# A change to a kernel

A Trainium2 kernel in raw Bass. Each change is traced through the code before it is run; then its result is given, and at the end why.

## The inputs

From the reference program:

~~~python
D_MODEL = 1024
BATCH = 1
SEQ = 512
DEPTH = 2
CHUNK = 64
EPS = 1e-6
PLE_DIM = 256
D_FF = 2816
FFN_RES = 0.5
N_EVEN = (DEPTH + 1) // 2
N_ODD = DEPTH // 2
GLA_HEADS = 4
GLA_V = D_MODEL // 2
GLA_DV = GLA_V // GLA_HEADS
GLA_QK = GLA_V // 2
GLA_DK = GLA_QK // GLA_HEADS
GLA_RANK = 16
GLA_GATE_TEMP = 16.0
LRU_WIDTH = D_MODEL // 2
LRU_BLOCKS = 8
LRU_BW = LRU_WIDTH // LRU_BLOCKS
CONV_W = 4
LRU_C = 8.0
MIX0_SPLITS = [int(c) for c in np.cumsum([GLA_QK, GLA_QK, GLA_V, GLA_V, GLA_RANK, LRU_WIDTH])]
MIX0_COLS = 2 * GLA_QK + 2 * GLA_V + GLA_RANK + 2 * LRU_WIDTH
MIX0_OUT = GLA_V + LRU_WIDTH
HG_DK = 128
HG_HEADS = D_MODEL // HG_DK
HG_DV = 128
HG_K = HG_HEADS * HG_DK
HG_V = HG_HEADS * HG_DV
MIX1_SPLITS = [HG_K, 2 * HG_K, 2 * HG_K + HG_V]
MIX1_COLS = 2 * HG_K + 2 * HG_V
MLA_HEADS = 8
QK_NOPE_DIM = 64
QK_ROPE_DIM = 32
V_HEAD_DIM = 64
Q_LORA_RANK = 256
KV_LORA_RANK = 128
QK_HEAD_DIM = QK_NOPE_DIM + QK_ROPE_DIM
D_ATTN = MLA_HEADS * V_HEAD_DIM
def setup_inputs(seed=0):
    out = dict(first_inputs(seed))
    for name, value in second_inputs(seed + 1).items():
        if name != "x":
            out[name + "_2"] = value
    return out
def setup_inputs(seed=0):
    import zlib
    import numpy as np
    out = dict(_drawn_inputs(seed))
    spreads = {}
    factors = {'ple_norm': 4.833,
     'gla_gate_bias': 3.187,
     'gla_head_norm': 2.734,
     'lru_conv_b': 2.976,
     'lru_ba': 8.0,
     'lru_bx': 8.0,
     'hgrn_lb_logits': 8.0,
     'hgrn_head_norm': 2.746,
     'norm2_w_2': 2.731,
     'b_ada_2': 3.376,
     'q_a_norm_w_2': 8.0,
     'kv_a_norm_w_2': 8.0,
     'q_nope_norm_w_2': 8.0,
     'q_pe_norm_w_2': 8.0,
     'k_nope_norm_w_2': 8.0,
     'k_pe_norm_w_2': 8.0,
     'conv_b_2': 8.0,
     'd_skip_2': 3.068,
     'ssd_norm_w_2': 4.032}
    for name, (base, spread) in spreads.items():
        noise = np.random.default_rng([zlib.crc32(name.encode()), seed]).standard_normal(out[name].shape)
        drawn = base * np.exp(spread * noise) if base else spread * noise
        out[name] = __import__('jax').numpy.asarray(drawn.astype(out[name].dtype))
    for name, factor in factors.items():
        out[name] = (out[name] * factor).astype(out[name].dtype)
    return out
~~~

## The kernel

This version passes the check below. Parts that the changes do not touch are left out, as marked.

~~~python
import numpy as np
from contextlib import ExitStack
import concourse.bass as bass
from concourse import mybir
F32 = mybir.dt.float32
F32R = mybir.dt.float32r
I32 = mybir.dt.int32
ALU = mybir.AluOpType
ACT = mybir.ActivationFunctionType
AX = mybir.AxisListType
MUL, ADD, SUB, MAX, MIN = ALU.mult, ALU.add, ALU.subtract, ALU.max, ALU.min
D, S, NF, FT, EPS = 1024, 512, 2816, 22, 1e-6
RAW, SUBS = 3, 3
C128 = slice(0, 128)
# ... lines 15 to 29 left out
    def then_inc(self, sig, key, by=1):
        sig.count(key, by)
        self.engine.prev = (sig, key)
        if self.inst is not None:
            self.inst.then_inc(sig.sem, by)
class Engine:
    def __init__(self, e):
        self.e, self.seen, self.prev, self.side = e, {}, None, []
    def wait_ge(self, sig, key):
        if self.e is None:
            return
        v = sig.value[key]
        if self.seen.get(sig.sem.name, 0) < v:
            self.seen[sig.sem.name] = v
            self.e.wait_ge(sig.sem, v)
    def own(self):
        if self.prev is not None:
            self.wait_ge(*self.prev)
    def issue(self, fn):
        return Issued(self, None if self.e is None else fn(self.e))
    def dma(self, dst, src):
        return self.issue(lambda e: e.dma_start(dst, src))
# ... lines 52 to 61 left out
class Scalar(Engine):
    def f(self, out, in_, func, **kw):
        return self.issue(lambda e: e.activation(out, in_, func, **kw))
class Vector(Engine):
    def tt(self, out, a, b, op):
        return self.issue(lambda e: e.tensor_tensor(out, a, b, op))
    def ts(self, out, a, s1, op0, s2=None, op1=None):
        if op1 is None:
            return self.issue(lambda e: e.tensor_scalar(out, a, s1, None, op0))
        return self.issue(lambda e: e.tensor_scalar(out, a, s1, s2, op0, op1))
    def stt(self, out, a, s, b, op0, op1):
        return self.issue(lambda e: e.scalar_tensor_tensor(out=out, in0=a, scalar=s, in1=b, op0=op0, op1=op1))
    def copy(self, out, a):
        return self.issue(lambda e: e.tensor_copy(out, a))
    def recip(self, out, a):
        return self.issue(lambda e: e.reciprocal(out, a))
    def scan(self, out, m, a):
        return self.issue(lambda e: e.tensor_tensor_scan(out, m, a, 0.0, MUL, ADD))
    def rmin(self, out, a):
# ... lines 81 to 86 stand in the diff
        return self.issue(lambda e: e.affine_select(out=out, in_=out, compare_op=op, fill=fill, base=base,
                                                    pattern=pattern, channel_multiplier=mult))
class Tensor(Engine):
    def mm(self, out, l, r, start=True, stop=True):
        return self.issue(lambda e: e.matmul(out, l, r, start=start, stop=stop, skip_group_check=True))
    def tr(self, out, in_, ident):
        return self.issue(lambda e: e.transpose(out, in_, ident))
# ... lines 94 to 117 left out
def build(nc, I, out):
    with ExitStack() as ctx:
# ... lines 120 to 122 left out
        def sb(name, shape, dt=F32, alias=None):
            n = 4 * int(np.prod(shape[1:]))
            o = off[0] if alias is None else alias
            if alias is None:
                off[0] += n + (-n) % 32
            return place(name, shape, dt, o), o
        x, _ = sb("x", [128, 8, S])
        hh, o_h = sb("hh", [128, 8, S], F32R)
        hl, o_l = sb("hl", [128, 8, S], F32R)
        sp, _ = sb("sp", [128, 16, S], F32, o_h)
        ar, o_a = sb("ar", [128, 2 * FT, S])
        uh, _ = sb("uh", [128, FT, S], F32R, o_a)
        ul, _ = sb("ul", [128, FT, S], F32R, o_a + FT * S * 4)
        ch, _ = sb("ch", [128, 8, S], F32R, o_a)
        cl, _ = sb("cl", [128, 8, S], F32R, o_a + 8 * S * 4)
        raw = [sb(f"raw{i}", [128, 2048])[0] for i in range(RAW)]
        wh = [sb(f"wh{i}", [128, 1024], F32R)[0] for i in range(SUBS)]
        wl = [sb(f"wl{i}", [128, 1024], F32R)[0] for i in range(SUBS)]
        VT, _ = sb("VT", [128, 3 * 128])
# ... lines 142 to 148 stand in the diff
        R, _ = sb("R", [128, S])
        sq = [sb(f"sq{i}", [128, S])[0] for i in range(2)]
        acc, _ = sb("acc", [128, S])
# ... lines 152 to 158 stand in the diff
        assert off[0] <= nc.sbuf_top, (off[0], nc.sbuf_top)
        psum = [ctx.enter_context(nc.psum_tensor(f"ps{i}", [128, S], F32)) for i in range(8)]
        def A(i, n=1):
            return ar[:, i, :] if n == 1 else ar[:, i:i + n, :]
        c_act = small[:, 0:8]
        clam = small[:, 8:12]
# ... lines 165 to 186 left out
        formed = signal("pe_formed")
        hi_split, lo_split, ada_summed = signal("hi_split"), signal("lo_split"), signal("ada_summed")
        emptied = [Emptied(ctx.enter_context(nc.semaphore(f"emptied{i}"))) for i in range(8)]
        hi_part, squared, curved = signal("hi_part"), signal("squared"), signal("curved")
        lo_part, x_new, summed, worked = signal("lo_part"), signal("x_new"), signal("summed"), signal("worked")
# ... lines 192 to 213 left out
        ada_at, ada_due = [], {}
        def plan_ada(n):
            for _ in range(n):
# ... lines 217 to 220 left out
                order.append(("ada", i, n))
                tail[n] = (ada_summed, i)
                ada_at.append(n_mm[0])
                ada_due[max(n_mm[0] + 1, 5)] = i
# ... lines 225 to 235 left out
        for st in STAGES:
# ... lines 237 to 257 left out
            elif st[0] == "mix2":
                l = st[1]
                W = I['w_in_2'][l]
                for k in range(2):
                    r = slice(512 * k, 512 * k + 512)
# ... lines 263 to 278 left out
        def raw_view(n):
            kt, width, _ = chunks[n]
# ... lines 281 to 286 left out
        def slices(g, half):
            hi, lo, src = split_views(g)
            k = slice(4 * half, 4 * half + 4)
# ... lines 290 to 306 left out
        vec_at, vec_moves, vec_rows = {}, [], [0, 128, 256]
        def vec(name, tile, src=None, n=None, pieces=None):
            r = vec_rows[tile]
            p = r - 128 * tile
            vec_at[name] = r
# ... lines 312 to 328 left out
        vec("b_ada", 1, I['b_ada_2'].rearrange("l (t p) -> (l t) p", p=128), 96)
# ... lines 330 to 350 left out
        def col(name, i=0):
            return VT[:, vec_at[name] + i:vec_at[name] + i + 1]
        def cols(name, i, n):
            return VT[:, vec_at[name] + i:vec_at[name] + i + n]
# ... lines 355 to 357 left out
        def apart():
            for _ in range(4):
                yield 1
        bank_of = {}
        class Banks:
            def __init__(self, pe):
                self.pe, self.turn, self.held, self.kept = pe, 0, set(), {}
# ... lines 365 to 380 left out
        def ps(key):
            return psum[bank_of.get(key, 0)]
        def left(key):
            return emptied[bank_of.get(key, 0)]
        def left_of(key):
            return (left(key), key)
        def pe_program(e):
            pe = Tensor(e)
# ... lines 389 to 400 stand in the diff
                pe.wait_ge(lo_split, key)
                hi, lo, _ = split_views(g)
                return hi, lo
            def operand(key, k):
                pe.wait_ge(hi_part, (*key, k))
                pe.wait_ge(lo_part, (*key, k))
# ... lines 407 to 443 left out
            def by_token(s, name, first, key, w=512):
                bs = [banks.take((s, name, "tok", first, t), True) for t in range(4)]
                for q in range(4):
# ... lines 447 to 449 left out
                    for t, b in enumerate(bs):
                        r = slice(128 * t, 128 * t + 128)
# ... lines 452 to 468 left out
            def along(key, v, hold=False):
                b = banks.take(key, hold)
                for k in range(4):
                    done = pe.tr(b[:, 128 * k:128 * k + 128], v[:, k:k + 1].to_broadcast([128, 128]), ident[:, :])
                done.then_inc(formed, key)
            def token_means(s):
                if s[0] in DEFERRED:
                    b = banks.take(("tm", s))
                    pe.wait_ge(summed, (s, 7))
                    for k in range(4):
                        done = pe.tr(b[:, 128 * k:128 * k + 128], acc[:, 128 * k:128 * k + 128], ident[:, :])
# ... lines 480 to 484 left out
            def entered(s):
                bs = [banks.take((s, "T", "tok", 0, t), True) for t in range(4)]
                row = banks.take((s, "row"), True)
                for q in range(4):
# ... lines 489 to 491 left out
                    for t, b in enumerate(bs):
                        r = slice(128 * t, 128 * t + 128)
# ... lines 494 to 505 left out
                pe.mm(row[:, 0:424], one.to_broadcast([128, 128]), adab[:, 0:424]).then_inc(formed, (s, "row"))
# ... lines 507 to 509 left out
            def opened(s, names):
# ... lines 511 to 516 left out
                for k in range(8):
# ... lines 518 to 530 left out
                    if k == 3:
                        b = banks.take((s, "c"))
                        pe.wait_ge(worked, (s, "shift"))
                        pe.tr(b[:, 0:128], adab[:, 0:128], ident[:, :])
                        pe.tr(b[:, 128:256], adab[:, 128:256], ident[:, :]).then_inc(formed, (s, "c"))
            def enter(s):
# ... lines 537 to 539 left out
                if s[0] in DEFERRED:
                    if s[0] == "ple":
                        praw = ar[:, 24:26, :].rearrange("p a n -> p (a n)").rearrange("p (b c) -> p b c", b=4)
                        pe.wait_ge(misc_in, (s, "in"))
                        for c in range(2):
                            b = banks.take((s, "pt", c), freed=(lo_part, (s, "p", c)))
                            for j in range(4):
                                done = pe.tr(b[:, 128 * j:128 * j + 128], praw[:, j, 128 * c:128 * c + 128], ident[:, :])
# ... lines 548 to 571 left out
            def output():
                for t in range(8):
# ... lines 574 to 579 left out
                    for k in range(4):
                        done = pe.tr(b[:, 128 * k:128 * k + 128], x[:, t, 128 * k:128 * k + 128], ident[:, :])
# ... lines 582 to 616 left out
            def ple(s, nxt):
# ... lines 618 to 620 left out
                def project(t):
# ... lines 622 to 624 left out
                    for k in range(2):
                        operand((s, "p"), k)
                        r = slice(128 * t, 128 * t + 128)
                        done = pe.three(b[:, :], wh4[:, k, r], wl4[:, k, r], ch[:, k, :], cl[:, k, :], k == 0, k == 1)
                    done.then_inc(formed, (s, "pj", t))
                for k in range(8):
                    product(s, ("gate", k), hh, hl, (s, "h"))
                    for t in ADDED.get(k, ()):
# ... lines 633 to 649 left out
            def mix0(s, nxt):
# ... lines 651 to 659 left out
                def decay():
# ... lines 661 to 665 left out
                    for _ in range(6):
                        yield 1
                    for t in range(2):
                        b = banks.take((s, "kt", t))
                        pe.wait_ge(worked, (s, "kd"))
                        for k in range(4):
                            done = pe.tr(b[:, 128 * k:128 * k + 128], A(18 + t)[:, 128 * k:128 * k + 128], ident[:, :])
# ... lines 673 to 688 left out
                def states(j):
# ... lines 690 to 692 left out
                    for i in range(2):
                        for h, b in enumerate(bs):
                            r = slice(64 * h, 64 * h + 64)
# ... lines 696 to 698 left out
                def frames(j):
# ... lines 700 to 702 left out
                    for i in range(2):
                        for d in range(4 * j, 4 * j + 4):
                            h0 = 64 * (d % 2)
                            c = 256 * (d // 2 % 2) + 128 * i
                            for q, b in enumerate(bs):
                                r = slice(64 * q, 64 * q + 64)
# ... lines 709 to 712 left out
                def turn(hd):
                    b = banks.take((s, "tt", hd))
                    pe.wait_ge(*left_of((s, "o", 1, 1)))
                    for k in range(4):
                        done = pe.tr(b[:, 128 * k:128 * k + 128], A(22 + k)[:, 128 * hd:128 * hd + 128], ident[:, :])
# ... lines 718 to 746 left out
            def mix1(s, nxt):
# ... lines 748 to 750 left out
                def decay(g):
                    for _ in range(11):
# ... lines 753 to 760 left out
                for t in range(8):
                    product(s, ("q", t), hh, hl, h)
                    pe.finish(dec[t // 4])
                    for i in TURNED[t]:
                        b = banks.take((s, "kt", i))
                        pe.wait_ge(worked, (s, "kd", i))
                        for k in range(4):
                            done = pe.tr(b[:, 128 * k:128 * k + 128], A(24 + i)[:, 128 * k:128 * k + 128], ident[:, :])
                        done.then_inc(formed, (s, "kt", i))
                stt_buf = [[A(40), A(41)], [A(42), T3[0][:, :]]]
                def states(j):
                    for q in range(2):
# ... lines 773 to 775 left out
                        for i in range(4):
                            c = slice(512 * q + 128 * i, 512 * q + 128 * i + 128)
                            for h, b in enumerate(bs):
                                r = slice(64 * h, 64 * h + 64)
# ... lines 780 to 782 left out
                def frames(j):
                    pe.wait_ge(curved, (s, "q", 7))
                    for q in range(2):
                        b = banks.take((s, "o", j, q), hold=True)
                        pe.wait_ge(*left_of((s, "st", 2 * j + 1, q)))
                        for i in range(4):
                            r = slice(128 * i, 128 * i + 128)
# ... lines 790 to 796 left out
                def turn(*heads):
                    for hd in heads:
# ... lines 799 to 801 left out
                        for k in range(4):
                            r = slice(128 * (hd % 4), 128 * (hd % 4) + 128)
                            done = pe.tr(b[:, 128 * k:128 * k + 128], A(24 + 2 * k + hd // 4)[:, r], ident[:, :])
# ... lines 805 to 832 left out
            def mix2(s, nxt):
# ... lines 834 to 839 left out
                for c in (2, 0, 1):
                    b = banks.take((s, "tt", c), freed=(lo_part, (s, "a", c)))
                    pe.wait_ge(*left_of((s, "T", "tok", 0, 3)))
                    for k in range(4):
                        done = pe.tr(b[:, 128 * k:128 * k + 128], Tt[:, k, 128 * c:128 * c + 128], ident[:, :])
# ... lines 845 to 955 left out
                def states():
# ... lines 957 to 973 left out
                    pe.mm(b[:, 0:32], one.to_broadcast([128, 128]), sq[0][:, 0:32]).then_inc(formed, (s, "ends"))
                    def turned(t):
# ... lines 976 to 1087 left out
            def constants():
# ... lines 1089 to 1093 left out
                pe.tr(b[:, 256:384], V[:, 2, :], ident[:, :]).then_inc(formed, "vt12")
# ... lines 1095 to 1105 left out
            pe.wait_ge(curved, "ident")
# ... lines 1107 to 1118 left out
            pe.tr(b[:, 0:32], V[0:32, 0, :], ident[0:32, 0:32]).then_inc(formed, "vt0")
# ... lines 1120 to 1129 left out
        def act_program(e):
# ... lines 1131 to 1134 left out
            def step(g):
                while at[0] < len(mms) and at[0] <= g + 2:
                    i = at[0]
                    at[0] += 1
                    hi, _, src = split_views(i)
# ... lines 1140 to 1200 left out
            def modulated(s, sh, t):
# ... lines 1202 to 1209 left out
                act.f(hh[:, t, :], bufs[t % 4][:, :], ACT.Identity, bias=mod[:, o + t:o + t + 1]).then_inc(hi_part, (s, "h", t))
# ... lines 1211 to 1527 left out
            def mix2(s, nxt):
# ... lines 1529 to 1549 left out
                    act.f(ch[:, c, :], ps((s, "tt", c))[:, :], ACT.Copy, scale=scale).then_inc(hi_part, (s, "a", c))
# ... lines 1551 to 1571 left out
                def q_squared(sd):
                    for k in range(4):
                        act.wait_ge(*left_of((s, "qu", sd, k)))
                    c = slice(384 * sd, 384 * sd + 384)
                    act.f(Qs[:, :, c], Qt[:, :, c], ACT.Square).then_inc(squared, (s, "q", sd))
                def q_root(sd):
                    c = slice(48 * sd, 48 * sd + 48)
# ... lines 1579 to 1653 left out
                def states():
# ... lines 1655 to 1662 left out
                    def turned(t):
# ... lines 1664 to 1685 left out
                    turned(4)
                    turned(5)
# ... lines 1688 to 1729 left out
                for hd in range(10):
# ... lines 1731 to 1740 left out
                    for k in {7: (0, 1), 8: (2,)}.get(hd, ()):
# ... lines 1742 to 1748 left out
            def constants():
                act.wait_ge(left("vt12"), "vt12")
                act.f(c_act, cols("c", 0, 8), ACT.Silu).then_inc(curved, "c_act")
                yield from apart()
# ... lines 1753 to 1758 left out
                yield from apart()
# ... lines 1760 to 1762 left out
                yield from apart()
                yield from apart()
# ... lines 1765 to 1768 left out
                yield from apart()
                yield from apart()
                yield from apart()
# ... lines 1772 to 1776 left out
                yield from apart()
            act.wait_ge(pooled, "ident")
            act.f(identr[:, :], ident0, ACT.Copy).then_inc(curved, "ident")
# ... lines 1780 to 1786 left out
            def split(g, half):
                hi, _, src, key = slices(g, half)
# ... lines 1789 to 1816 left out
        def dve_program(e):
            dve = Vector(e)
            at = [0]
            begun = set()
            def shifted(g, some=None):
                s, first = shift_of[g]
                n, _, _, t0, tn = shape[g]
                w, rows, o = (256, some, 24) if s[0] == "ffn2" else (424, range(t0, t0 + tn), 0)
                src = raw_view(n)
                dve.wait_ge(raw_in[n % RAW], n)
                for t in rows:
# ... lines 1828 to 1834 stand in the diff
                            dve.wait_ge(formed, (("ffn2", 0), "c"))
                        dve.ts(adab[:, 0:w], src[:, t, 0:w], shift, MUL).then_inc(worked, (s, "shift", 0))
                    else:
                        dve.own()
# ... lines 1839 to 1851 stand in the diff
                        return
                    at[0] += 1
                    if o[0] == "mm":
                        hi, lo, src = split_views(o[1])
                        dve.wait_ge(hi_split, o[1])
                        dve.tt(lo, src, hi.bitcast(F32), SUB).then_inc(lo_split, o[1])
                    else:
                        _, i, n = o
# ... lines 1860 to 1872 stand in the diff
                    return
                step(g)
                dve.advance()
            def begin(s, names):
                for n in names:
                    step(G_of[(s, *names[0])])
                    begun.add(G_of[(s, *n)])
# ... lines 1880 to 1908 left out
            def after(nxt, t):
                if nxt is None:
                    return
                if nxt[0] in DEFERRED:
                    norm_tile(nxt, t)
                else:
                    gained(nxt, t)
# ... lines 1916 to 1922 stand in the diff
                at_sh = 48 * s[1] + 8 * sh
                def low(t):
                    dve.wait_ge(hi_part, (s, "h", t))
                    dve.stt(hl[:, t, :], bufs[t % 4][:, :], mod[:, at_sh + t:at_sh + t + 1], hh[:, t, :].bitcast(F32), ADD,
                            SUB).then_inc(lo_part, (s, "h", t))
                for t in range(8):
# ... lines 1929 to 1949 left out
            def token_roots(s):
                dve.wait_ge(formed, ("tm", s))
                if s[0] in DEFERRED:
                    dve.rsum(tk, ps(("tm", s))[:, :].rearrange(tok4, b=4)).then_inc(left(("tm", s)), ("tm", s))
                else:
                    dve.copy(tk, ps(("tm", s))[:, 0:4]).then_inc(left(("tm", s)), ("tm", s))
            def enter(s):
# ... lines 1957 to 1959 left out
                if s[0] in DEFERRED:
                    begin(s, names[:2])
                    if s[0] == "ple":
# ... lines 1963 to 1965 left out
                        for c in range(4):
                            r = slice(512 * c, 512 * c + 512)
# ... lines 1968 to 1988 left out
                dve.rsum(t8[4][:, 0:2], ps((s, "c"))[:, 0:256].rearrange("p (a n) -> p a n", a=2)).then_inc(left((s, "c")), (s, "c"))
# ... lines 1990 to 1993 left out
            def output():
                bufs = [T1[0], T1[1], T3[0], T3[1], sq[0], sq[1], acc, R]
                for t in range(8):
# ... lines 1997 to 2000 left out
                    if t % 2 == 0:
                        dve.wait_ge(formed, ("res", t))
                        dve.copy(bufs[t][:, :], ps(("res", t))[:, :]).then_inc(left(("res", t)), ("res", t))
# ... lines 2004 to 2007 left out
            def ffn(s, nxt):
# ... lines 2009 to 2035 left out
                for m in range(4):
                    for k0 in (0, 8, 16):
                        for a in range(2):
# ... lines 2039 to 2041 left out
                            if m == 3 and nxt and nxt[0] == "mix2":
                                for q in {(8, 1): (0,), (16, 0): (1, 2), (16, 1): (3,)}.get((k0, a), ()):
                                    shifted(G_of[(nxt, "T", q)])
                            if k0 == 16:
# ... lines 2046 to 2048 left out
                                f = 0.5 if s[0] == "ffn" else mod[:, 48 * s[1] + 40 + t:48 * s[1] + 41 + t]
# ... lines 2050 to 2074 left out
            def ple(s, nxt):
# ... lines 2076 to 2093 left out
                for k in range(8):
# ... lines 2095 to 2102 left out
                    for t in ADDED.get(k, ()):
                        add(t)
                    for t in ADDED.get(k, ()):
# ... lines 2106 to 2111 left out
                if nxt[0] == "final":
                    step(G_of[(to, "T", 0)])
                    dve.wait_ge(formed, ("tm2", nxt))
                    dve.copy(r2, ps(("tm2", nxt))[:, 0:4]).then_inc(left(("tm2", nxt)), ("tm2", nxt))
# ... lines 2116 to 2136 left out
            def shares(dst, n, p=32):
                return dve.copy(dst[p:p + 32, 0:8 * n].rearrange("p (c n) -> p c n", n=n),
                                ident[p:p + 32, p:p + 8].unsqueeze(2).to_broadcast([32, 8, n]))
# ... lines 2140 to 2150 left out
            def mix0(s, nxt):
# ... lines 2152 to 2161 left out
                def decay():
# ... lines 2163 to 2178 left out
                    for j in range(2):
                        cv = A(16 + j).rearrange("p (c n) -> p c n", n=64)
                        dve.wait_ge(worked, (s, "scan", 1))
                        dve.tt(A(j).rearrange("p (c n) -> p c n", n=64), cv[:, :, 63:64].to_broadcast([128, 8, 64]), cv,
# ... lines 2183 to 2236 left out
                def states(j):
                    for c in (2 * j, 2 * j + 1):
# ... lines 2239 to 2241 left out
                        if c == 0:
                            dve.copy(sts[:, 0, :], ps(k)[:, :]).then_inc(left(k), k)
                        else:
                            dve.wait_ge(*left_of((s, "st", c - 1)))
                            dve.wait_ge(curved, (s, "gc", 1))
                            for i in range(2):
                                r = slice(256 * i, 256 * i + 256)
                                o = dve.stt(sts[:, c, r], sts[:, c - 1, r], Gc[:, i, c:c + 1], ps(k)[:, r], MUL, ADD)
                                o.then_inc(*((left(k), k) if i else (worked, (*k, 0))))
                def frames(j):
                    for q in range(2):
                        c = slice(16 + 8 * j + 4 * q, 20 + 8 * j + 4 * q)
                        dve.wait_ge(squared, (s, "o", j, q))
                        dve.rsum(sm[:, c], sq[q][:, :].rearrange(tok4, b=4)).then_inc(worked, (s, "osum", j, q))
                    c = slice(16 + 8 * j, 24 + 8 * j)
                    dve.own()
                    dve.ts(sm[:, c], sm[:, c], 1 / 128, MUL, s2=EPS, op1=ADD).then_inc(worked, (s, "ov", j))
                def scaled(j):
                    dst = A(22 + 2 * j, 2).rearrange("p a (i q n) -> p a i q n", i=2, q=2)
                    for q in range(2):
# ... lines 2262 to 2264 left out
                        dve.tt(dst[:, :, :, q, :], ps(k)[:, :].rearrange("p (a i n) -> p a i n", a=2, i=2),
                               r.unsqueeze(3).to_broadcast([128, 2, 2, 128]), MUL).then_inc(left(k), k)
# ... lines 2267 to 2314 left out
            def mix1(s, nxt):
# ... lines 2316 to 2319 left out
                def decay(g):
                    ts = range(4 * g, 4 * g + 4)
                    z4, w4 = A(16 + 4 * g, 4), A(8 + 4 * g, 4)
                    for _ in range(4):
# ... lines 2324 to 2342 left out
                    for t in ts:
                        cv = A(16 + t).rearrange("p (c n) -> p c n", n=64)
                        dve.tt(A(8 + t).rearrange("p (c n) -> p c n", n=64), cv[:, :, 63:64].to_broadcast([128, 8, 64]),
# ... lines 2346 to 2360 left out
                for t in range(8):
# ... lines 2362 to 2367 left out
                    for i in TURNED[t]:
                        k = (s, "kt", i)
                        dve.wait_ge(formed, k)
                        dve.copy(kdt[:, :, 128 * i:128 * i + 128], ps(k)[:, :].rearrange("p (b n) -> p b n", b=4)).then_inc(left(k), k)
                stt_buf = [[A(40), A(41)], [A(42), T3[0][:, :]]]
                def states(j):
                    for c in (2 * j, 2 * j + 1):
                        new, old = stt_buf[c % 2], stt_buf[(c + 1) % 2]
                        for q in range(2):
                            k = (s, "st", c, q)
                            dve.wait_ge(formed, k)
                            if c == 0:
                                dve.copy(new[q], ps(k)[:, :]).then_inc(left(k), k)
# ... lines 2381 to 2385 left out
                            for i in range(4):
                                r = slice(128 * i, 128 * i + 128)
                                o = dve.stt(new[q][:, r], old[q][:, r], Gc[:, 4 * q + i, c:c + 1], ps(k)[:, r], MUL, ADD)
                                o.then_inc(*((left(k), k) if i == 3 else (worked, (*k, i))))
                def frames(j):
                    for q in range(2):
                        c = slice(8 * j + 4 * q, 8 * j + 4 * q + 4)
                        dve.wait_ge(squared, (s, "o", j, q))
                        dve.rsum(sm[:, c], T1[q][:, :].rearrange(tok4, b=4)).then_inc(worked, (s, "osum", j, q))
                    c = slice(8 * j, 8 * j + 8)
                    dve.own()
                    dve.ts(sm[:, c], sm[:, c], 1 / 128, MUL, s2=EPS, op1=ADD).then_inc(worked, (s, "om", j))
                def scaled(j):
                    for q in range(2):
                        k = (s, "o", j, q)
                        r = sm[:, 8 * j + 4 * q:8 * j + 4 * q + 4].unsqueeze(2).to_broadcast([128, 4, 128])
# ... lines 2402 to 2436 left out
            def mix2(s, nxt):
# ... lines 2438 to 2472 left out
                    dve.stt(cl[:, c, :], ps((s, "tt", c))[:, :], scale, ch[:, c, :].bitcast(F32), MUL, SUB).then_inc(lo_part, (s, "a", c))
                Ts = A(24, 4)
                dve.wait_ge(squared, (s, "T"))
                for i, (a, n) in enumerate(((0, 256), (256, 128), (384, 32))):
                    dve.rsum(st[:, 4 * i:4 * i + 4], Ts[:, :, a:a + n]).then_inc(worked, (s, "tsum") if i == 2 else (s, "tsum", i))
# ... lines 2478 to 2487 left out
                for k in range(4):
                    dve.wait_ge(formed, (s, "kn", k))
                    dve.copy(Kt[:, k, :], ps((s, "kn", k))[:, :]).then_inc(left((s, "kn", k)), (s, "kn", k))
# ... lines 2491 to 2499 left out
                def over(sd, i, e, n):
                    r = stats(ss, sd, i)
                    dve.own()
                    return dve.stt(r, r, 1 / n, e.unsqueeze(2).to_broadcast([128, 4, 4]), MUL, ADD)
                def sums(sd):
                    dve.wait_ge(squared, (s, "q", sd))
                    q = Qs.rearrange("p b (h n) -> p b h n", n=96)[:, :, 4 * sd:4 * sd + 4, :]
                    for i, (a, n) in ((1, (0, 64)), (2, (64, 32))):
                        dve.rsum(stats(ss, sd, i), q[:, :, :, a:a + n]).then_inc(worked, (s, "qsum", sd, i))
                    over(sd, 1, em[:, 0:4], 64).then_inc(worked, (s, "ss", sd, 1))
                    over(sd, 2, em[:, 0:4], 32).then_inc(worked, (s, "ss", sd))
                def normed(sd):
                    c = slice(48 * sd, 48 * sd + 48)
# ... lines 2513 to 2516 left out
                    CW, SW = (A(38)[:, a:a + 128].rearrange(tok4, b=4).unsqueeze(2).to_broadcast([128, 4, 4, 32]) for a in (256, 384))
                    dve.own()
                    dve.tt(pe, pe, stats(rs, sd, 2).unsqueeze(3).to_broadcast([128, 4, 4, 32]), MUL).then_inc(worked, (s, "qpn", sd))
# ... lines 2520 to 2528 left out
                def normed_nope(sd):
                    q, kn = by_head(Qt, 96, sd)[:, :, :, 0:64], by_head(Kt, 64, sd)
                    dve.wait_ge(worked, (s, "rs", sd))
                    dve.tt(q, q, stats(rs, sd, 1).unsqueeze(3).to_broadcast([128, 4, 4, 64]), MUL).then_inc(worked, (s, "qn", sd))
                    dve.tt(kn, kn, stats(rs, sd, 0).unsqueeze(3).to_broadcast([128, 4, 4, 64]), MUL).then_inc(worked, (s, "qkn", sd))
                dve.wait_ge(squared, (s, "k"))
                for sd in range(2):
                    dve.rsum(stats(ss, sd, 0), by_head(A(24, 4), 64, sd)).then_inc(worked, (s, "ksum") if sd else (s, "ksum", 0))
# ... lines 2537 to 2540 left out
                for k in range(4):
# ... lines 2542 to 2545 left out
                    dve.copy(Qt[:, k, 384:768], ps((s, "qu", 1, k))[:, 0:384]).then_inc(left((s, "qu", 1, k)), (s, "qu", 1, k))
# ... lines 2547 to 2557 left out
                def heads_turned(hd):
# ... lines 2559 to 2562 left out
                    dve.copy(Q[0:96, :], ps((s, "qt", hd))[0:96, :]).then_inc(left((s, "qt", hd)), (s, "qt", hd))
# ... lines 2564 to 2588 left out
                def states():
# ... lines 2590 to 2599 left out
                    def turned(t):
# ... lines 2601 to 2603 left out
                        dve.tt(o, ps(k)[:, :].rearrange("p (b h n) -> p b h n", b=4, h=2),
                               TKt[:, 0, :, 2 * t:2 * t + 2].unsqueeze(3).to_broadcast([128, 4, 2, 64]), MUL).then_inc(left(k), k)
                    def decayed(t):
                        heads4 = "p b (h n) -> p b h n"
                        c = slice(128 * t, 128 * t + 128)
                        dve.wait_ge(*left_of((s, "xt", t)))
                        dve.wait_ge(curved, (s, "de"))
                        dve.tt(xd4[:, :, c].rearrange(heads4, h=2), xt[:, :, c].rearrange(heads4, h=2),
                               de[:, :, 2 * t:2 * t + 2].unsqueeze(3).to_broadcast([128, 4, 2, 64]), MUL).then_inc(worked, (s, "xd", t))
                    def state(c):
                        k = (s, "sn", c)
                        if c == 0:
                            dve.wait_ge(formed, k)
                            dve.copy(PV[1], ps(k)[:, :]).then_inc(left(k), k)
# ... lines 2618 to 2620 left out
                        dve.tt(PV[c + 1].rearrange("p (h n) -> p h n", h=8), PV[c].rearrange("p (h n) -> p h n", h=8),
                               cd[:, c, :].unsqueeze(2).to_broadcast([128, 8, 64]), MUL).then_inc(worked, (s, "pv", c))
# ... lines 2623 to 2643 left out
                    def frame_sums(t, dst):
                        k = (s, "ystat", t)
                        dve.wait_ge(formed, (s, "ys", t))
                        dve.rsum(dst, ps(k)[:, :].rearrange(tok4, b=4)).then_inc(left(k), k)
                    dve.wait_ge(formed, (s, "dtk"))
                    dve.copy(T1[0][:, 0:64], ps((s, "dtk"))[:, 0:64]).then_inc(left((s, "dtk")), (s, "dtk"))
                    dve.wait_ge(formed, (s, "ends"))
                    dve.copy(al, ps((s, "ends"))[:, 0:32].rearrange("p (h b) -> p b h", b=4)).then_inc(left((s, "ends")), (s, "ends"))
                    dve.own()
                    dve.tt(de, TKt[:, 1], al, SUB).then_inc(worked, (s, "de"))
                    for c in range(3):
                        turned(c)
                    yield 1
                    turned(3)
# ... lines 2658 to 2660 left out
                    for g in range(2):
                        k = (s, "gm", g)
                        dve.wait_ge(formed, k)
                        dve.copy(Gm[g], ps(k)[:, :]).then_inc(left(k), k)
# ... lines 2665 to 2712 left out
                def between():
# ... lines 2714 to 2723 left out
                    if i == 4:
# ... lines 2725 to 2728 left out
                        dve.tt(cm[:, 0:32].rearrange("p (h b) -> p h b", b=4),
                               ad.rearrange(tok4, b=4)[:, :, 127].unsqueeze(1).to_broadcast([128, 8, 4]),
                               ident[:, 32:40].unsqueeze(2).to_broadcast([128, 8, 4]), MUL).then_inc(worked, (s, "ends"))
# ... lines 2732 to 2741 left out
                for hd in range(10):
# ... lines 2743 to 2753 left out
                    for k in {8: (0, 1), 9: (2,)}.get(hd, ()):
                        mixed(k)
                while next(ssd, 0):
                    pass
                for k in (4, 5, 3, 6, 7):
                    if k > 5:
                        scaled(k - 4)
                    mixed(k)
# ... lines 2762 to 2767 stand in the diff
                dve.own()
                dve.wait_ge(curved, "lam2")
                dve.stt(t8[3][:, 0:4], cols("lru_lambda", 0, 4), 0.0, t8[2][:, 0:4], MIN, SUB).then_inc(worked, "lam3")
                dve.own()
                dve.ts(clam, t8[3][:, 0:4], 8.0, MUL).then_inc(worked, "clam")
                yield from apart()
                l0, l1 = cols("hgrn_lb_logits", 0, 8), cols("hgrn_lb_logits", 8, 8)
                dve.own()
                dve.tt(t8[0], l0, l1, MAX).then_inc(worked, "lb max")
                dve.own()
                dve.tt(t8[1], l0, t8[0], SUB).then_inc(worked, "lb in0")
                dve.tt(t8[2], l1, t8[0], SUB).then_inc(worked, "lb in")
                yield from apart()
                dve.wait_ge(curved, "lb1")
# ... lines 2782 to 2793 left out
                yield from apart()
# ... lines 2795 to 2797 left out
                yield from apart()
                yield from apart()
                dve.wait_ge(formed, "skip")
                dve.copy(dskip, ps("skip")[:, 0:8]).then_inc(left("skip"), "skip")
# ... lines 2802 to 2808 left out
                dve.copy(pos, A(41)[:, 4:8].bitcast(I32)).then_inc(worked, "a0")
                dve.own()
                dve.tt(angle, pos.unsqueeze(2).to_broadcast([128, 4, 16]), rowv[:, 0:16].unsqueeze(1).to_broadcast([128, 4, 16]),
# ... lines 2812 to 2821 left out
                yield from apart()
                yield from apart()
                dve.wait_ge(curved, "half2")
                dve.ts(turns[:, 0, :, :], turns[:, 0, :, :], -2.0, MUL, s2=1.0, op1=ADD).then_inc(worked, "cos")
            def copied(t):
                dve.wait_ge(formed, ("xin", t))
                dve.copy(x[:, t, :], ps(("xin", t))[:, :]).then_inc(x_new, (None, t))
# ... lines 2829 to 2836 left out
            dve.copy(VT[:, 0:32], ps("vt0")[:, 0:32]).then_inc(left("vt0"), "vt0")
# ... lines 2838 to 2859 left out
        def pool_program(e):
            pool = Vector(e)
            n = [0]
            def then(inst, key=None):
                n[0] += 1
                inst.then_inc(pooled, ("op", n[0]) if key is None else key)
                pool.own()
            def chunk_mask(dst, w, key):
                then(pool.set(dst, 1.0))
                then(pool.set(dst.rearrange("p (c n) -> p c n", n=w)[:, :, 0:1], 0.0), key)
            def power(dst, src, w, key):
                then(pool.tt(dst, src, mhalf[:, 0:w] if w == 4 else mhalf[:, 0:1].to_broadcast([128, w]), ALU.pow), key)
            then(pool.set(ident0, 0.0))
# ... lines 2873 to 2880 stand in the diff
            then(pool.set(one, 1.0), "consts")
            vectors(pool, 1)
            vectors(pool, 2)
            def roots(s):
                if s is not None:
                    pool.wait_ge(*left_of(("tm", s)))
                    power(rtok, tk, 4, ("rtok", s))
# ... lines 2888 to 2902 left out
            def mix0(s, nxt):
                wbd = ar[:, 42:44, :].rearrange("p a (t n) -> p a t n", n=128)
                pool.wait_ge(used, end_of(BEFORE[s]))
                then(pool.set(ar[:, 42:44, :], 0.0))
# ... lines 2907 to 2925 left out
            def mix2(s, nxt):
                pool.wait_ge(used, end_of(BEFORE[s]) if BEFORE[s][0] != "final" else end_of(BEFORE[BEFORE[s]]))
                chunk_mask(sq[0][:, :], 128, (s, "mask"))
                then(pool.set(A(43), 0.0), (s, "cm"))
# ... lines 2930 to 2935 left out
                for i in range(2):
                    for j in range(2):
                        w = signed[:, 64 * i + 32 * j:64 * i + 32 * j + 32].unsqueeze(1).to_broadcast([128, 4, 32])
                        t4 = tables[i][j].rearrange(tok4, b=4)
                        for h in range(2):
                            c = slice(16 * h, 16 * h + 16)
                            then(pool.tt(t4[:, :, c], turns[:, j, :, :], w[:, :, c], MUL))
# ... lines 2943 to 2949 left out
                then(pool.tt(kn, pe4, scr[:, 32:36].unsqueeze(2).to_broadcast([128, 4, 32]), MUL))
                then(pool.tt(pe4, kn, CW, MUL))
                for h in range(2):
                    then(pool.tt(tk2[:, :, 16 * h:16 * h + 16], kn[:, :, 16 - 16 * h:32 - 16 * h], SW[:, :, 16 * h:16 * h + 16], MUL))
                then(pool.tt(pe4, pe4, tk2, ADD), (s, "kpe"))
# ... lines 2955 to 2963 left out
                then(pool.set(X3[:, :].bitcast(F32), 0.0), (s, "X3"))
# ... lines 2965 to 2979 left out
            for w, src in rows:
                pool.dma(rowv[:, at:at + w], src.to_broadcast([128, w])).then_inc(misc_in, ("row", at), 16)
# ... lines 2982 to 3019 left out
        everything = [*raw_in, *vec_in, *x_in, first_in, misc_in, stored, used, formed, hi_split, lo_split, ada_summed, *emptied,
# ... lines 3021 to 3031 left out
def kernel(**inputs):
    import concourse.bacc as _bacc
    from concourse.bass_utils import run_bass_kernel_spmd as _run
# ... lines 3035 to 3046 left out
~~~

## The check

Each version is built for the chip and then run in the instruction-level simulator with its race detector on. The run must end, and the outputs must be finite and agree with the reference within bounds. A version can fail by a data race, a semaphore race, a deadlock, NaN or inf, wrong values, a read of memory that it has not written, or a refusal by the build. The simulator fills memory that was never written with NaN and refuses most reads of bytes that still belong to an earlier tile.

## Change 1, to the kernel above

~~~diff
--- before.py
+++ after.py
@@ -81,6 +81,8 @@
         return self.issue(lambda e: e.tensor_reduce(out, a, AX.X, MIN))
     def rsum(self, out, a):
         return self.issue(lambda e: e.tensor_reduce(out, a, AX.X, ADD))
+    def turn_squares(self, out, a):
+        return self.issue(lambda e: e.transpose(out, a))
     def set(self, out, v):
         return self.issue(lambda e: e.memset(out, v))
     def select(self, out, pattern, base, mult, op, fill):
@@ -142,7 +144,7 @@
         identr, _ = sb("ident", [128, 128], F32R)
         ident = identr[:, :].bitcast(F32)
         ones, _ = sb("ones", [128, 128])
-        tri, _ = sb("tri", [128, 128])
+        quarter, _ = sb("quarter", [128, 128])
         above, _ = sb("above", [128, 128], F32R)
         turns, _ = sb("turns", [128, 2, 4, 16])
         rowv, _ = sb("rowv", [128, 144])
@@ -152,7 +154,8 @@
         T1 = [sb(f"T1{i}", [128, S])[0] for i in range(2)]
         X3, o_3 = sb("X3", [128, S], F32R)
         T3 = [sb("T30", [128, S], F32, o_3)[0], sb("T31", [128, S])[0]]
-        adab, _ = sb("ada", [128, 424])
+        adab, _ = sb("ada", [128, 512])
+        adaq, _ = sb("adaq", [128, 64])
         mod, _ = sb("mod", [128, 96])
         G, _ = sb("G", [128, 8])
         small, _ = sb("small", [128, 160])
@@ -389,12 +392,11 @@
             banks = Banks(pe)
             begun = set()
             def step(g):
-                if g in ada_due:
+                if ada_due.get(g, 0) % 8 == 7:
                     i = ada_due[g]
                     b = banks.take(("ada", i))
-                    pe.wait_ge(ada_summed, i)
-                    pe.tr(b[:, 0:128], adab[:, 0:128], ident[:, :])
-                    pe.tr(b[:, 128:256], adab[:, 128:256], ident[:, :]).then_inc(formed, ("ada", i))
+                    pe.wait_ge(worked, ("ada", i))
+                    pe.mm(b[:, 0:64], quarter[:, :], adaq[:, :]).then_inc(formed, ("ada", i))
             def weights(g, k=4):
                 key = (g, "low") if g < 2 and k < 4 else g
                 pe.wait_ge(hi_split, key)
@@ -1828,7 +1830,7 @@
                     k = first + t
                     shift = mod[:, 48 * s[1] + o + k:48 * s[1] + o + k + 1]
                     if k == 0:
-                        dve.wait_ge(worked, ("mod", 47))
+                        dve.wait_ge(*left_of(("ada", 47)))
                         if s[0] == "ffn2":
                             dve.wait_ge(formed, (("mix2", s[1]), "row"))
                         elif s[1]:
@@ -1839,13 +1841,15 @@
                         dve.stt(adab[:, 0:w], src[:, t, 0:w], shift, adab[:, 0:w], MUL,
                                 ADD).then_inc(worked, (s, "shift", k) if k < 7 else (s, "shift"))
             def step(g):
-                if g in ada_due:
+                if ada_due.get(g, 0) % 8 == 7:
                     i = ada_due[g]
-                    v = vec_at["b_ada"] + 2 * i
+                    v = vec_at["b_ada"] + 2 * i - 14
                     dve.wait_ge(formed, ("ada", i))
-                    dve.rsum(mod[:, 2 * i:2 * i + 2], ps(("ada", i))[:, 0:256].rearrange("p (a n) -> p a n", a=2)).then_inc(left(("ada", i)), ("ada", i))
-                    dve.own()
-                    dve.tt(mod[:, 2 * i:2 * i + 2], mod[:, 2 * i:2 * i + 2], VT[:, v:v + 2], ADD).then_inc(worked, ("mod", i))
+                    for q in range(4):
+                        p = slice(32 * q, 32 * q + 32)
+                        o = dve.tt(mod[p, 2 * i - 14:2 * i + 2], ps(("ada", i))[p, 0:64].rearrange("p (c q) -> p c q", q=4)[:, :, q],
+                                   VT[p, v:v + 16], ADD)
+                        o.then_inc(*((worked, ("mod", i, q)) if q < 3 else (left(("ada", i)), ("ada", i))))
                 while at[0] < len(order):
                     o = order[at[0]]
                     if (o[1] > g + 2) if o[0] == "mm" else (g < 2):
@@ -1860,13 +1864,18 @@
                         src = raw_view(n)
                         dve.wait_ge(raw_in[n % RAW], n)
                         dve.wait_ge(curved, "c_act")
-                        if i:
-                            dve.wait_ge(formed, ("ada", i - 1))
+                        dve.own()
                         dve.ts(adab[:, 0:256], src[:, 0, :], c_act[:, 0:1], MUL).then_inc(worked, ("ada", i, 0))
                         for t in range(1, 8):
                             dve.own()
                             dve.stt(adab[:, 0:256], src[:, t, :], c_act[:, t:t + 1], adab[:, 0:256], MUL,
                                     ADD).then_inc(*((worked, ("ada", i, t)) if t < 7 else (ada_summed, i)))
+                        dve.own()
+                        dve.turn_squares(adab[:, 256:512], adab[:, 0:256]).then_inc(worked, ("ada", i, "turned"))
+                        dve.own()
+                        if i % 8 == 0 and i:
+                            dve.wait_ge(formed, ("ada", i - 1))
+                        dve.rsum(adaq[:, 8 * (i % 8):8 * (i % 8) + 8], adab[:, 256:512].rearrange("p (b n) -> p b n", n=32)).then_inc(worked, ("ada", i))
             def product(s, *name):
                 g = G_of[(s, *name)]
                 if g in begun:
@@ -1916,7 +1925,7 @@
                 add_square(nxt, t)
             def gains(s, name, sc):
                 l = s[1]
-                dve.wait_ge(worked, ("mod", 47))
+                dve.wait_ge(*left_of(("ada", 47)))
                 return dve.stt(G[:, :], mod[:, 48 * l + 8 * sc:48 * l + 8 * sc + 8], 1.0, cols(name, 8 * l, 8), ADD, MUL)
             def modulated(s, sh, r, key=None):
                 bufs = [T1[0], T1[1], T3[0], T3[1]]
@@ -2762,6 +2771,11 @@
                 begin(s, [("out", 0), ("out", 1)])
                 out_product(s, nxt, lambda t: mod[:, 48 * l + 16 + t:48 * l + 17 + t], True)
             def constants():
+                for q in range(4):
+                    p = slice(32 * q, 32 * q + 32)
+                    dve.copy(quarter[p, :].rearrange("p (c n) -> p c n", n=32),
+                             ident[p, p].unsqueeze(1).to_broadcast([32, 4, 32])).then_inc(worked, ("quarter", q))
+                yield from apart()
                 dve.wait_ge(formed, "vt12")
                 dve.copy(VT[:, 32:384], ps("vt12")[:, 32:384]).then_inc(left("vt12"), "vt12")
                 yield from apart()
@@ -2873,8 +2887,6 @@
             then(pool.set(ar[:, 40, 0:384], 0.0), "v0")
             then(pool.select(ident0, [[-1, 128]], 0, 1, ALU.not_equal, 1.0), "ident")
             then(pool.set(ones[:, :], 1.0 / D))
-            then(pool.set(tri[:, :], 1.0))
-            then(pool.select(tri[:, :], [[1, 128]], 0, -1, ALU.is_ge, 0.0))
             then(pool.set(above0, 0.0))
             then(pool.select(above0, [[-1, 128]], 0, 1, ALU.is_ge, 1e30), "above")
             then(pool.set(mhalf, -0.5))
~~~

### Trace

1. The hunks in order.
 - Vector gains `turn_squares`, a VectorE transpose.
 - `tri` becomes `quarter` [128,128]. `adab` grows from 424 to 512 columns and `adaq` [128,64] is new: 88·4 + 64·4 = 608 bytes more per partition.
 - PE `step` acts only for i = 7, 15, …, 47, with one matmul `quarter` × `adaq` in place of two transposes.
 - The DVE shift and `gains` wait on the emptied semaphore of `("ada", 47)` instead of `("mod", 47)`.
 - DVE `step` evacuates 16 columns of `mod` in four quadrant adds.
 - The DVE ada branch drops the per-i wait on `formed`, then adds a transpose and a reduction.
 - DVE `constants` gets a new first section that writes `quarter`, followed by `yield from apart()`.
 - Pool loses the two `tri` instructions.

2. Space: 608 bytes of growth is small, and the total is not formed here.

3. Is the arithmetic right? The Trainium skill says the VectorE transpose works in independent 32×32 blocks. So `adab[32q+a, 256+32b+n]` = old `[32q+n, 32b+a]`. The sum over n leaves in `adaq[32q+a, b]` the quadrant sum of column 32b+a. The matmul with `quarter[32q+m, 32c+n]` = δ(m,n) sums over the four quadrants and repeats the result in each. For i = 7, column 8·i' + 4c + q' of quadrant q' is tile column 2i'+c. The view `"p (c q) -> p c q"` with q=4 picks 16 such columns and puts them in `mod[p, 0:16]`. For i = 47 it fills `mod[p, 80:96]`, and the bias starts at `b_ada + 80`. The values agree.

4. Are the operands legal? The matmul is fp32 with N = 64, 256 bytes of one bank. Each quadrant add has one PSUM input and one SBUF input, both starting at the quadrant of the output. The transpose has both dimensions divisible by 32. Nothing here is refused on the printed rules.

5. `adab` reuse. Trip i = 0: `ts` writes 0:256, the chain ends with `ada_summed`, `own()` precedes the transpose, and `own()` precedes the reduction. Trip i = 1: `dve.own()` waits for the previous DVE operation, so the transpose has read 0:256. PE no longer reads `adab` here, so dropping the `formed` wait is covered by that line.

6. `adaq` reuse. Trip i = 8 writes columns 0:8 that the matmul of ada 7 reads. `if i % 8 == 0 and i: dve.wait_ge(formed, ("ada", i - 1))` stands before the `rsum`. Trips 9 to 15 write columns 8 to 63 after it on the same queue. Trip 47 writes 56:64, and PE waits on `worked, ("ada", 47)`. The order holds both ways.

7. `mod` readers. The shift overwrites `adab[:, 0:424]`, including part of 256:512 that the reduction of ada 47 reads. The wait on the emptied entry of `("ada", 47)` follows the q = 3 add, which waited on `formed`, which waited on that reduction. That closes it. The changed bank rotation from fewer `banks.take` calls rests on lines left out.

8. Removed `tri`: no printed line uses it. The remaining pool keys `"ident"`, `"above"` and `"consts"` stay.

9. `quarter` reads `ident`, written by ACT under `curved, "ident"`. PE waits on that key before its `vt0` transpose, and DVE copies `ps("vt0")`. Assuming that `vt0` copy waits on `formed, "vt0"` (its wait line is left out), the order reaches DVE before the side program runs.

10. Does the new section delay anything that others wait for? Before the change the first stretch of DVE `constants` was `dve.wait_ge(formed, "vt12")` and the copy that increments `left("vt12")`. Now the first stretch writes `quarter`, and `apart()` yields four times. DVE `product` ends in `step(g)`, `dve.advance()`. If the side program moves on by one yield at a time, its first four advances stop inside `apart()`, and the copy of `vt12` is issued only at the fifth.

11. Who needs it earlier? ACT's `constants` is unchanged and begins with `act.wait_ge(left("vt12"), "vt12")`, before its first yield, then makes `c_act`. ACT therefore stops at its first advance until DVE's fifth. ACT's `step(g)` issues high splits only up to `g + 2`. If its first advance follows group 0, it has issued splits 0, 1 and 2. DVE `step(1)` handles group 3 and waits `dve.wait_ge(hi_split, 3)`. That split stands behind ACT's blocked wait. DVE has not made the fifth advance by then and cannot make it.

12. A second path to the same cycle: the ada branch waits `dve.wait_ge(curved, "c_act")` and is allowed from g = 2. The floor in `ada_due[max(n_mm[0] + 1, 5)]` suggests that the first ada is planned early. Were it met at `step(2)`, DVE would wait on `c_act`, ACT on `left("vt12")`, and DVE would not have made the fifth advance. In the old order the copy came with the first advance, which served both waits.

13. Could unseen lines break the cycle? The body of `advance` (among lines 52 to 61) and the start of the programs (2838 to 2859) are left out. Several advances before the first group, or one that takes more than one yield, would clear it. The printed structure, with sections spaced by `apart()` to match across engines, points to one yield per call. DVE's list moved by a whole spacing while ACT's did not.

14. Weighing. Arithmetic, buffer reuse and legality all close. The delayed copy of `vt12` is the one serious finding, independent of timing if each advance takes one yield. The forecast is a deadlock near the first groups, with ACT waiting for `vt12` to be emptied and DVE waiting for ACT before its delayed section. The doubt lies in how often the side programs advance.

Verdict before the run: it deadlocks (chance of passing: 34 in 100).

### Result

The version deadlocked.

~~~text
DeadlockException: Deadlock detected!
simulate(): machine quiescent with 7 timeline(s) still parked — deadlock:
  Core 0: ACT waits for DVE, DVE waits for ACT.
  Core 0: ACT is stuck at I-16999 (Activation, kernel.py:64): emptied4 (Sem122) is 0 and must be >= 1. DVE I-20258 (TensorCopy, kernel.py:75) would add 1, but comes 45 instructions after I-20175, where DVE is stuck; 91 more instructions would add to it.
  Core 0: DVE is stuck at I-20175 (EventSemaphore, just before kernel.py:70): curved (Sem128) is 6 and must be >= 7. ACT I-16999 (Activation, kernel.py:64) would add 1, but ACT is stuck at it; 288 more instructions would add to it.
  Core 0: PE is stuck at I-298 (EventSemaphore, just before kernel.py:93): hi_split (Sem115) is 6 and must be >= 7. ACT I-17002 (Activation, kernel.py:64) would add 1, but comes 2 instructions after I-16999, where ACT is stuck; 542 more instructions would add to it.
  Core 0: SP is stuck at I-25970 (DMACopy, kernel.py:51): ada_summed (Sem117) is 0 and must be >= 1. DVE I-20190 (TensorScalarPtr, kernel.py:73) would add 1, but comes 8 instructions after I-20175, where DVE is stuck; 47 more instructions would add to it.
  Core 0: PL is stuck at I-25708 (TensorTensor, kernel.py:67): emptied5 (Sem123) is 0 and must be >= 7. ACT I-18710 (Activation, kernel.py:64) would add 1, but comes 1012 instructions after I-16999, where ACT is stuck; 85 more instructions would add to it.
~~~

## Trying a fix

Steps 10 and 12 found it: DVE I-20175 waits for `c_act` (`curved` 6, needs 7); ACT I-16999 needs `emptied4` at 1 from the `vt12` copy, I-20258, 45 instructions on. The extra `apart()` must go; filling `quarter` after the `formed` wait keeps that copy early.

~~~diff
--- before.py
+++ after.py
@@ -2772,10 +2772,9 @@
                 out_product(s, nxt, lambda t: mod[:, 48 * l + 16 + t:48 * l + 17 + t], True)
             def constants():
+                dve.wait_ge(formed, "vt12")
                 for q in range(4):
                     p = slice(32 * q, 32 * q + 32)
                     dve.copy(quarter[p, :].rearrange("p (c n) -> p c n", n=32),
                              ident[p, p].unsqueeze(1).to_broadcast([32, 4, 32])).then_inc(worked, ("quarter", q))
-                yield from apart()
-                dve.wait_ge(formed, "vt12")
                 dve.copy(VT[:, 32:384], ps("vt12")[:, 32:384]).then_inc(left("vt12"), "vt12")
                 yield from apart()
~~~

The `vt12` copy returns to the first stretch, and every later section of DVE `constants` regains its old spacing against ACT and PE. The four `quarter` copies add no wait, read `ident` after PE has used it, and leave the `vt12` copy last, so the next `own()` sees what it saw before. No space changes. The remaining risk is a value or race fault in the new ada path that the deadlock hid; its printed order and index arithmetic hold. Chance of passing: 86 in 100.

The patched version passed the check.

The run confirms that the patched order ends with right values in the simulator; the patched version was not run on a chip. The patch cures the fault and keeps the whole ada path. It adds no wait; the four `quarter` copies now precede the `vt12` copy in its stretch. "The extra `apart()` must go" is too strong: the `vt12` copy has to come early, and a pause after it was not tried. No other printed place needs mending.

## Why change 1 failed

The deciding rule comes from the code and the message: each engine's increment stands behind its own blocked wait, so neither wait can be met. Before the change, the `vt12` copy stood in the first stretch of DVE `constants`, ahead of any `apart()`, so it was issued before DVE reached the `c_act` wait of its ada branch. The new section and its `apart()` moved the copy behind that wait. A chip run was not made. The Trainium skill's guide to hangs lists an unsatisfiable set of semaphore waits as a cause, so a chip would hang too.

The trace in hindsight. The forecast was right, and steps 10 and 12 decided it.

Step 11 chose a wrong blocking wait: "DVE `step(1)` handles group 3 and waits `dve.wait_ge(hi_split, 3)`". The message has DVE at the `curved` wait before the `ts`, and PE is the engine short of `hi_split`. Step 12 called the true pair "A second path"; it is the reported one.

Steps 10 to 13 rest on the unprinted `advance`, and its one yield per call remains a guess. The deadlock settles that it did not clear the cycle. The patched version's pass settles, for the simulator, the doubts on bank turns, space and the removed `tri`.

To carry over. When work is inserted ahead of a section in one engine's spaced side program, list what that section releases, and check whether another engine's unmoved section needs it before making something the first engine's main program waits for.
